# Two-layer trunk with dilated attention, gated mixing and Strassen-Winograd feed-forward

A Trainium2 kernel in Tile, and a series of changes to it. Each change is traced through the code, then its result is given.

The kernel runs two layers over 256 rows of 2048 columns: a fused input projection, dilated attention and a gated mixing branch, an output projection, and a gated feed-forward part whose matrix products use seven Winograd products on quarter blocks. The projection and feed-forward weights arrive by DMA as `raw` tiles, are split by ScalarE and VectorE into a high and a low float32r part, and enter PSUM as three matmuls per product. A Python loop walks a list of items, each with a `prep` and a `run`. Generator jobs, stepped by `run_jobs` against a modelled clock `q.pe`, issue norms, attention, transposes and bank evacuation between the matmuls. Tile adds the semaphores, while the leases, `live`, `held` and the `drain` calls decide the order in which tiles of one tag are first written.

## The inputs

The reference program's inputs, by name, type and shape:

~~~text
x: float32 [1, 256, 2048]
mix_norm: float32 [2, 2048]
w_in: float32 [2, 2048, 7168]
a_ln_g: float32 [2, 8, 128]
a_ln_b: float32 [2, 8, 128]
a_w_s: float32 [2, 8, 128, 128]
a_b_s: float32 [2, 8, 128]
q_norm: float32 [2, 128]
k_norm: float32 [2, 128]
a_out_norm: float32 [2, 1024]
b_out_norm: float32 [2, 1024]
w_out: float32 [2, 2048, 2048]
ffn_norm: float32 [2, 2048]
w_gate: float32 [2, 2048, 5632]
w_up: float32 [2, 2048, 5632]
w_down: float32 [2, 5632, 2048]
~~~

## The kernel

This version passes the check below.

~~~python
from contextlib import ExitStack
import concourse.bass as bass
import concourse.tile as tile
from concourse import mybir
from concourse._compat import with_exitstack
from concourse.masks import make_identity
F32 = mybir.dt.float32
F32R = mybir.dt.float32r
BF16 = mybir.dt.bfloat16
ACTF = mybir.ActivationFunctionType
ALU = mybir.AluOpType
P = 128
D = 2048
SEQ = 256
NT = SEQ // P
DEPTH = 2
KD = D // P
NG = 8
NH = 8
HH = 4
W = 512
D_FF = 5632
NFF = D_FF // W
KFF = D_FF // P
A_WIDTH = 1024
DIL = ((128, 1), (512, 4), (2048, 16))
NQ = len(DIL)
EPS = 1e-6
BIG = 1e30
KC = 4
HK = 2
S_GU = 4
FORMS = ("11", "22", "S1", "S3", "S2", "12", "S4")
SLOTS = 22
PLAIN_RAW, PLAIN_RING = 3, 4
UNIT_RAW, UNIT_RING = 5, 6
CHUNKS = ((4, 4), (4, 4), (3, 2))
MM_NS = 227
FFN_LIMIT = 30000
H_NS = 4000
MARGIN_NS = 800
BACKLOG_NS = 4000
UNIT_NS = 3000
UNITS = 3
WARM = 9
X_NS = 3000
START_NS = 6000
class Queues:
    def __init__(self):
        self.pe = 0.0
        self.at = {"act": 0.0, "dve": 0.0, "pool": 0.0}
        self.chain = 0.0
    def spend(self, engine, ns):
        start = max(self.at[engine], self.chain, self.pe)
        self.at[engine] = start + ns
        self.chain = start + ns + 90
    def spend_pe(self, ns):
        self.pe = max(self.pe, self.chain) + ns
        self.chain = self.pe + 90
    def backlog(self):
        return max(self.at["act"], self.at["dve"]) - self.pe
class Engine:
    def __init__(self, queues, engine, name, cost):
        self._q, self._e, self._name, self._cost = queues, engine, name, cost
    def __getattr__(self, op):
        f = getattr(self._e, op)
        def call(**kw):
            n = 1
            for d in kw["out"].shape[1:]:
                n *= d
            self._q.spend(self._name, self._cost(op, n, kw))
            return f(**kw)
        return call
def act_cost(op, n, kw):
    return 150 + 0.84 * n + (0 if isinstance(kw.get("scale", 1.0), float) else 90)
def dve_cost(op, n, kw):
    if op == "bn_stats":
        n = 128
    return 120 + n * (0.52 if op == "tensor_scalar" else 1.05)
def pool_cost(op, n, kw):
    return 1000
class Lease:
    def __init__(self, q, n):
        self.q, self.free = q, [0.0] * n
    def can(self, n):
        return sum(f <= self.q.pe for f in self.free) >= n
    def take(self, n=1):
        if not self.can(n):
            yield lambda: self.can(n)
        self.free.sort()
        del self.free[:n]
    def give(self, n=1):
        self.free += [self.q.chain] * n
class Raw:
    def __init__(self, srcs, cap):
        self.srcs, self.cap, self.tile = srcs, cap, None
class Item:
    def __init__(self, slots, cap, prep, run):
        self.slots, self.cap, self.prep, self.run = slots, cap, prep, run
        self.early = None
@with_exitstack
def trunk_kernel(ctx: ExitStack, tc: tile.TileContext, aps: dict):
    nc = tc.nc
    PSUM = bass.MemoryType.PSUM
    q = Queues()
    act = Engine(q, nc.scalar, "act", act_cost)
    dve = Engine(q, nc.vector, "dve", dve_cost)
    pool = Engine(q, nc.gpsimd, "pool", pool_cost)
    t2_lease = Lease(q, 2)
    rot_lease = Lease(q, 1)
    sd_lease = Lease(q, 2)
    sc_lease = Lease(q, 1)
    unit_lease = Lease(q, UNITS)
    mm_lease = Lease(q, 4)
    const = ctx.enter_context(tc.tile_pool(name="const", bufs=1))
    gen = ctx.enter_context(tc.tile_pool(name="gen", bufs=SLOTS))
    tmp = ctx.enter_context(tc.tile_pool(name="tmp", bufs=2))
    st_p = ctx.enter_context(tc.tile_pool(name="st_p", bufs=32))
    mm_p = ctx.enter_context(tc.tile_pool(name="mm_p", bufs=4, space=PSUM))
    sc_p = ctx.enter_context(tc.tile_pool(name="sc_p", bufs=1, space=PSUM))
    sd_p = ctx.enter_context(tc.tile_pool(name="sd_p", bufs=2, space=PSUM))
    def slot(shape, dtype, name):
        return gen.tile(list(shape), dtype, tag="g", name=name)
    def t2(name, shape=(P, W), dtype=F32):
        return tmp.tile(list(shape), dtype, tag="t2", name=name)
    def stat(name, shape):
        return st_p.tile(list(shape), F32, tag="st", name=name)
    def side(name, shape=(P, 2, SEQ)):
        return sd_p.tile(list(shape), F32, tag="sd", name=name)
    ident = const.tile([P, P], F32, name="ident")
    mhalf = const.tile([P, 16], F32, name="mhalf")
    junk = const.tile([P, W], BF16, name="junk")
    masks = const.tile([P, NQ, P + SEQ], BF16, name="masks")
    mixg = const.tile([P, DEPTH, KD], F32, name="mixg")
    ffng = const.tile([P, DEPTH, KD], F32, name="ffng")
    aog = const.tile([P, DEPTH, NG], F32, name="aog")
    bog = const.tile([P, DEPTH, NH], F32, name="bog")
    bs = const.tile([P, DEPTH, NG], F32, name="bs")
    xs = [const.tile([P, D], F32, name=f"xs{t}") for t in range(NT)]
    def rsqrt(out, in_, scale, n):
        flat = 1
        for d in n:
            flat *= d
        s = stat("rsq", [P, *n])
        e = mhalf[:, :flat]
        if len(n) == 2:
            e = e.rearrange("p (a b) -> p a b", a=n[0])
        dve.tensor_scalar(out=s, in0=in_, scalar1=scale, scalar2=EPS, op0=ALU.mult, op1=ALU.add)
        pool.tensor_tensor(out=out, in0=s, in1=e, op=ALU.pow)
    def pause(ns):
        q.chain = max(q.chain, q.pe) + ns
        yield
    class Job:
        def __init__(self, steps, limit):
            self.steps = steps
            self.limit = limit
            self.t = q.pe
            self.when = None
        def step(self):
            saved, q.chain = q.chain, self.t
            try:
                self.when = next(self.steps)
            except StopIteration:
                jobs.remove(self)
            self.t, q.chain = q.chain, saved
    jobs = []
    def add(steps, limit=BACKLOG_NS):
        jobs.append(Job(steps, limit))
        jobs.sort(key=lambda job: -job.limit)
    def run_jobs(extra=0):
        for job in list(jobs):
            if job.t + MARGIN_NS <= q.pe and (job.when is None or job.when()):
                if q.backlog() <= job.limit + extra:
                    job.step()
    def drain(ready):
        stuck = 0
        while not ready():
            assert stuck < 2000, "operand is never made"
            stuck += 1
            q.pe += 100
            run_jobs(1000)
    def split_scaled(hi, lo, src, g):
        act.activation(out=hi, in_=src, func=ACTF.Copy, scale=g)
        dve.scalar_tensor_tensor(
            out=lo, in0=src, scalar=g, in1=hi.bitcast(F32), op0=ALU.mult, op1=ALU.subtract)
    def transpose_pair(src_of, c0, name):
        tp = side(name)
        for i in range(2):
            for t in range(NT):
                q.spend_pe(108)
                nc.tensor.transpose(
                    out=tp[:, i, t * P:(t + 1) * P], in_=src_of(t)[:, (c0 + i) * P:(c0 + i + 1) * P],
                    identity=ident)
        return tp
    def quad_T(src_of, put, g_of, name):
        yield from sd_lease.take(2)
        both = slot([P, 2, 4, SEQ], F32R, name)
        hi, lo = both[:, 0], both[:, 1]
        tps = [transpose_pair(src_of, 2 * pr, name + "p") for pr in range(2)]
        yield
        for pr in range(2):
            tp = tps[pr]
            if g_of is None:
                sl = slice(2 * pr, 2 * pr + 2)
                act.activation(out=hi[:, sl, :], in_=tp, func=ACTF.Copy)
                dve.tensor_tensor(
                    out=lo[:, sl, :], in0=tp, in1=hi[:, sl, :].bitcast(F32), op=ALU.subtract)
            else:
                for i in range(2):
                    k = 2 * pr + i
                    split_scaled(hi[:, k, :], lo[:, k, :], tp[:, i, :], g_of(k))
            sd_lease.give()
            if pr == 0:
                yield
        put(hi, lo)
    class Layer:
        pass
    layers = [Layer() for _ in range(DEPTH)]
    for l, L in enumerate(layers):
        L.l = l
        L.xT = {}
        L.fT = {}
        L.aT = {}
        L.bT = {}
        L.hT = {}
        L.kv = {}
        L.kvt = {}
        L.tab_ready = False
    def operand(table):
        def get(kt, t):
            drain(lambda: kt // 4 in table)
            hi, lo = table[kt // 4]
            sl = slice(t * P, (t + 1) * P)
            return hi[:, kt % 4, sl], lo[:, kt % 4, sl]
        return get
    def row_scale(ssq, n, width, name):
        r = const.tile([P, NT], F32, name=name)
        s = stat("rs", [P, NT])
        dve.tensor_reduce(out=s, in_=ssq, axis=mybir.AxisListType.X, op=ALU.add)
        rsqrt(r, s, 1.0 / width, (NT,))
        return r
    def layer_consts(L):
        l = L.l
        yield from pause(9000)
        yield from t2_lease.take(2)
        tabs = slot([P, 2, 4 * SEQ], F32, "tab")
        L.tab = tabs[:, 0, :].rearrange("p (a b t d) -> p a b t d", a=2, b=2, t=NT)
        cs = tabs[:, 1, :2 * NT * P].rearrange("p (j t d) -> p j t d", j=2, t=NT)
        nc.sync.dma_start(out=cs, in_=aps["cs"])
        g = [t2("gn", (P, 2, P)) for _ in range(2)]
        for i, nm in enumerate(("k_norm", "q_norm")):
            nc.sync.dma_start(out=g[i], in_=aps[nm][l].partition_broadcast(P))
        yield from pause(6000)
        for i in range(2):
            for j in range(2):
                for t in range(NT):
                    dve.scalar_tensor_tensor(
                        out=L.tab[:, j, i, t, :], in0=cs[:, j, t, :],
                        scalar=1.0 if i == 0 else -(P ** -0.5), in1=g[i][:, j, :],
                        op0=ALU.mult, op1=ALU.mult)
            t2_lease.give()
            yield
        L.tab_ready = True
        yield from pause(50000)
        ln = slot([P, 2, A_WIDTH], F32, "ln")
        L.lng, L.lnb = ln[:, 0, :], ln[:, 1, :]
        L.wsT = tabs[:, 1, :].rearrange("p (g d) -> p g d", g=NG)
        nc.sync.dma_start(out=L.lng, in_=aps["a_ln_g"][l].partition_broadcast(P))
        nc.sync.dma_start(out=L.lnb, in_=aps["a_ln_b"][l].partition_broadcast(P))
        nc.sync.dma_start(out=L.wsT, in_=aps["a_w_s"][l])
        yield from pause(9000)
        pool.affine_select(
            out=L.wsT, in_=L.wsT, pattern=[[0, NG], [1, P]], compare_op=ALU.is_ge, fill=0.0,
            base=0, channel_multiplier=-1)
    def qk_done(L, pair, first):
        def job(Z):
            yield lambda: hasattr(L, "r")
            ssq = stat("qss", [P, NT, HH])
            for t in range(NT):
                for h in range(HH):
                    act.activation(
                        out=junk[:, :P], in_=Z[t][:, h * P:(h + 1) * P], func=ACTF.Square,
                        scale=L.r[:, t:t + 1], accum_out=ssq[:, t, h:h + 1])
                yield
            f = stat("qf", [P, NT, HH])
            rsqrt(f, ssq, 1.0 / P, (NT, HH))
            yield lambda: L.tab_ready
            yield from rot_lease.take()
            rot = slot([P, 4, W], F32, "rot")
            f2 = stat("qf2", [P, NT, HH])
            for t in range(NT):
                dve.tensor_scalar(
                    out=f2[:, t, :], in0=f[:, t, :], scalar1=L.r[:, t:t + 1], scalar2=None,
                    op0=ALU.mult)
            ro = []
            pns = []
            for t in range(NT):
                pn = rot[:, t, :].rearrange("p (h d) -> p h d", h=HH)
                dve.tensor_tensor(
                    out=pn, in0=Z[t].rearrange("p (h d) -> p h d", h=HH),
                    in1=f2[:, t, :].unsqueeze(2).to_broadcast([P, HH, P]), op=ALU.mult)
                pns.append(pn)
                yield
            mm_lease.give(2)
            for t in range(NT):
                pn = pns[t]
                o = rot[:, NT + t, :].rearrange("p (h d) -> p h d", h=HH)
                A, B = (L.tab[:, j, 0 if first else 1:2, t, :] for j in range(2))
                hf = P // 2
                def each(tab):
                    n = tab.shape[2]
                    return tab.unsqueeze(2).to_broadcast([P, tab.shape[1], HH // tab.shape[1], n])
                def heads(a):
                    return a.rearrange("p (c h) d -> p c h d", c=A.shape[1])
                for a, b in ((0, hf), (hf, 0)):
                    dve.tensor_tensor(
                        out=heads(o[:, :, a:a + hf]), in0=heads(pn[:, :, b:b + hf]),
                        in1=each(B[:, :, a:a + hf]), op=ALU.mult)
                yield
                dve.tensor_tensor(
                    out=heads(pn), in0=heads(pn), in1=each(A), op=ALU.mult)
                dve.tensor_tensor(out=o, in0=o, in1=pn, op=ALU.add)
                ro.append(o.rearrange("p h d -> p (h d)"))
                yield
            yield from sd_lease.take(2)
            if pair not in L.kvt:
                L.kvt[pair] = slot([P, 2, HH, SEQ], F32, "qkT")
            dst = L.kvt[pair][:, 0 if first else 1]
            tps = [transpose_pair(lambda t: ro[t], 2 * pr, "qkp") for pr in range(2)]
            rot_lease.give()
            yield
            for pr in range(2):
                act.activation(out=dst[:, 2 * pr:2 * pr + 2, :], in_=tps[pr], func=ACTF.Copy)
                sd_lease.give()
            if first:
                L.kv[pair, "k"], L.kv[pair, 0] = dst[:, 0:2], dst[:, 2:4]
            else:
                L.kv[pair, 1], L.kv[pair, 2] = dst[:, 0:2], dst[:, 2:4]
        return job
    def v_done(L, half):
        def job(Z):
            vb = slot([P, 2, NT, W], F32, "vb")
            v, b_out = vb[:, 0], vb[:, 1]
            for t in range(NT):
                act.activation(out=v[:, t, :], in_=Z[t], func=ACTF.Copy, scale=L.r[:, t:t + 1])
            mm_lease.give(2)
            left = [HH * NT]
            for pair in (2 * half, 2 * half + 1):
                yield lambda: all((pair, w) in L.kv for w in ("k", 0, 1, 2))
                for h in range(2):
                    for t in range(NT):
                        yield from unit_lease.take()
                        yield from sc_lease.take()
                        add(attn_unit(L, pair, h, t, v, b_out, left), UNIT_NS)
                        yield
            yield lambda: not left[0]
            for t in range(NT):
                act.activation(
                    out=junk, in_=b_out[:, t, :], func=ACTF.Square,
                    accum_out=L.bss[:, t, half:half + 1])
            yield
            if half == 1:
                L.r_b = row_scale(L.bss, 2, 1024, f"rb{L.l}")
            yield from quad_T(
                lambda t: b_out[:, t, :], lambda hi, lo: L.bT.__setitem__(half, (hi, lo)),
                lambda k: bog[:, L.l, half * HH + k:half * HH + k + 1], "bT")
        return job
    def attn_unit(L, pair, h, t, v, b_out, left):
        n = (t + 1) * P
        kT = L.kv[pair, "k"]
        c0 = (pair % 2 * 2 + h) * P
        sp = slot([P, 2, NQ + 1, n], F32, "sp")
        s, p = sp[:, 0], sp[:, 1]
        ps = s[:, NQ, :]
        pT = p[:, NQ, :].rearrange("p (c k) -> p c k", k=P)
        sc = sc_p.tile([P, 2 * W], F32, tag="sc", name="sc")
        sc = sc[:, :NQ * SEQ].rearrange("p (g k) -> p g k", g=NQ)
        for g in range(NQ):
            q.spend_pe(1.67 * n)
            nc.tensor.matmul(
                out=sc[:, g, :n], lhsT=L.kv[pair, g][:, h, t * P:(t + 1) * P], rhs=kT[:, h, :n],
                start=True, stop=True)
        yield
        m = stat("m", [P, 1])
        moff = 0 if t == 0 else P
        dve.tensor_tensor_reduce(
            out=s[:, :NQ, :], in0=sc[:, :, :n], in1=masks[:, :, moff:moff + n], scale=1.0,
            scalar=3.0e38, op0=ALU.add, op1=ALU.min, accum_out=m)
        sc_lease.give()
        lsum = stat("l", [P, 1])
        act.activation(
            out=p[:, :NQ, :], in_=s[:, :NQ, :], func=ACTF.Exp, scale=-1.0, bias=m, accum_out=lsum)
        yield
        dve.tensor_tensor(out=ps, in0=p[:, 0, :], in1=p[:, 1, :], op=ALU.add)
        dve.tensor_tensor(out=ps, in0=ps, in1=p[:, 2, :], op=ALU.add)
        rl = stat("rl", [P, 1])
        dve.reciprocal(out=rl, in_=lsum)
        yield
        yield from sd_lease.take()
        tp = side("pT", (P, t + 1, P))
        for c in range(t + 1):
            q.spend_pe(108)
            nc.tensor.transpose(out=tp[:, c, :], in_=ps[:, c * P:(c + 1) * P], identity=ident)
        yield
        act.activation(out=pT, in_=tp, func=ACTF.Copy)
        sd_lease.give()
        yield
        yield from sd_lease.take()
        o = side("o", (P, P))
        for c in range(t + 1):
            q.spend_pe(214)
            nc.tensor.matmul(
                out=o, lhsT=pT[:, c, :], rhs=v[:, c, c0:c0 + P], start=c == 0, stop=c == t)
        yield
        act.activation(
            out=b_out[:, t, c0:c0 + P], in_=o, func=ACTF.Copy, scale=rl)
        sd_lease.give()
        unit_lease.give()
        left[0] -= 1
    def gv_done(L, blk):
        def job(Z):
            yield from t2_lease.take(2)
            if blk == 0:
                L.vh = slot([P, 2, NT, HH, P], F32, "vh")
            vh = L.vh[:, blk]
            vg = []
            for t in range(NT):
                a = t2("vg")
                act.activation(out=a, in_=Z[t], func=ACTF.Gelu, scale=L.r[:, t:t + 1])
                vg.append(a)
            mm_lease.give(2)
            yield
            mv = stat("mv", [P, NT, HH, 2])
            for t in range(NT):
                for g in range(HH):
                    bst = stat("bst", [P, 6])
                    dve.bn_stats(out=bst, in_=vg[t][:, g * P:(g + 1) * P])
                    dve.bn_aggr(out=mv[:, t, g, :], in_=bst)
                yield
            rstd = stat("rstd", [P, NT, HH])
            rsqrt(rstd, mv[:, :, :, 1], 1.0, (NT, HH))
            yield
            for t in range(NT):
                for g in range(HH):
                    dve.tensor_scalar(
                        out=vh[:, t, g, :], in0=vg[t][:, g * P:(g + 1) * P],
                        scalar1=mv[:, t, g, 0:1], scalar2=rstd[:, t, g:g + 1],
                        op0=ALU.subtract, op1=ALU.mult)
                t2_lease.give()
                yield
                flat = vh[:, t, :, :].rearrange("p h d -> p (h d)")
                sl = slice(blk * W, (blk + 1) * W)
                dve.tensor_tensor(out=flat, in0=flat, in1=L.lng[:, sl], op=ALU.mult)
                dve.tensor_tensor(out=flat, in0=flat, in1=L.lnb[:, sl], op=ALU.add)
                yield
            L.kv["vh", blk] = vh
        return job
    def gu_done(L, blk):
        def job(Z):
            uo = slot([P, 2, NT, HH, P], F32, "uo")
            ug, ao = uo[:, 0], uo[:, 1]
            for t in range(NT):
                act.activation(
                    out=ug[:, t, :, :].rearrange("p h d -> p (h d)"), in_=Z[t], func=ACTF.Gelu,
                    scale=L.r[:, t:t + 1])
            mm_lease.give(2)
            yield lambda: ("vh", blk) in L.kv
            vh = L.kv["vh", blk]
            yield from sd_lease.take(2)
            gts = [side("gt", (P, 2, NT, P)) for pr in range(2)]
            for g in range(HH):
                q.spend_pe(427)
                nc.tensor.matmul(
                    out=gts[g // 2][:, g % 2, :, :], lhsT=L.wsT[:, blk * HH + g, :],
                    rhs=vh[:, :, g, :], start=True, stop=True)
            yield
            for g in range(HH):
                dve.scalar_tensor_tensor(
                    out=ao[:, :, g, :], in0=gts[g // 2][:, g % 2, :, :],
                    scalar=bs[:, L.l, blk * HH + g:blk * HH + g + 1], in1=ug[:, :, g, :],
                    op0=ALU.add, op1=ALU.mult)
                if g % 2:
                    sd_lease.give()
            yield
            rows = [ao[:, t, :, :].rearrange("p h d -> p (h d)") for t in range(NT)]
            for t in range(NT):
                act.activation(
                    out=junk, in_=rows[t], func=ACTF.Square, accum_out=L.ass[:, t, blk:blk + 1])
            yield from quad_T(
                lambda t: rows[t], lambda hi, lo: L.aT.__setitem__(blk, (hi, lo)),
                lambda k: aog[:, L.l, blk * HH + k:blk * HH + k + 1], "aT")
            if blk == 1:
                L.r_a = row_scale(L.ass, 2, 1024, f"ra{L.l}")
        return job
    class Forms:
        def __init__(self, halves, s):
            self.halves, self.s, self.ready = halves, s, set()
        def at(self, f):
            h = self.halves[FORMS.index(f)]
            return h[:, 0, :self.s, :], h[:, 1, :self.s, :]
        def get(self, f, k):
            drain(lambda: f in self.ready)
            hi, lo = self.at(f)
            return hi[:, k, :], lo[:, k, :]
    def form_halves(n, name):
        tiles = [slot([P, 2, 2, 4, P], F32R, name) for _ in range(n // 2)]
        return [t[:, h] for t in tiles for h in range(2)]
    def raw_T(src_of, dst, g_of, name):
        yield from sd_lease.take(2)
        tps = [transpose_pair(src_of, 2 * pr, name) for pr in range(2)]
        yield
        for pr in range(2):
            if g_of is None:
                act.activation(out=dst[:, 2 * pr:2 * pr + 2, :], in_=tps[pr], func=ACTF.Copy)
            else:
                for i in range(2):
                    k = 2 * pr + i
                    act.activation(
                        out=dst[:, k, :], in_=tps[pr][:, i, :], func=ACTF.Copy, scale=g_of(k))
            sd_lease.give()
            yield
    def make_forms(F, xg):
        def quarter(t, h):
            return xg[:, h, :F.s, t * P:(t + 1) * P]
        a11, a12, a21, a22 = quarter(0, 0), quarter(0, 1), quarter(1, 0), quarter(1, 1)
        def split(f, src):
            hi, lo = F.at(f)
            act.activation(out=hi, in_=src, func=ACTF.Copy)
            dve.tensor_tensor(out=lo, in0=src, in1=hi.bitcast(F32), op=ALU.subtract)
            F.ready.add(f)
        split("11", a11)
        yield
        split("22", a22)
        yield
        dve.tensor_tensor(out=a22, in0=a21, in1=a22, op=ALU.add)
        dve.tensor_tensor(out=a21, in0=a11, in1=a21, op=ALU.subtract)
        yield
        split("S1", a22)
        yield
        dve.tensor_tensor(out=a11, in0=a22, in1=a11, op=ALU.subtract)
        split("S3", a21)
        yield
        split("12", a12)
        yield
        split("S2", a11)
        yield
        dve.tensor_tensor(out=a12, in0=a12, in1=a11, op=ALU.subtract)
        split("S4", a12)
    def x_columns(j, ssq, put, g_of, scale_done):
        cols = slice(j * W, (j + 1) * W)
        for t in range(NT):
            act.activation(
                out=junk, in_=xs[t][:, cols], func=ACTF.Square, accum_out=ssq[:, t, j:j + 1])
        yield from put(j, lambda t: xs[t][:, cols], lambda k: g_of(4 * j + k))
        if j == D // W - 1:
            scale_done()
    def put_plain(table, name):
        def put(j, src_of, g_of):
            yield from quad_T(src_of, lambda hi, lo: table.__setitem__(j, (hi, lo)), g_of, name)
        return put
    def put_f(L):
        plain = put_plain(L.fT, "fT")
        def put(j, src_of, g_of):
            if j >= 2:
                yield from plain(j, src_of, g_of)
                return
            if j == 0:
                L.xg = slot([P, 2, 4, SEQ], F32, "xg")
            yield from raw_T(src_of, L.xg[:, j], g_of, "fTp")
            if j == 1:
                L.f_halves = form_halves(8, "fF")
                L.fF = Forms(L.f_halves, S_GU)
                yield from make_forms(L.fF, L.xg)
        return put
    def wout_done(L, j, part):
        def job(Z):
            yield lambda: hasattr(L, "r_" + part)
            cols = slice(j * W, (j + 1) * W)
            r = L.r_a if part == "a" else L.r_b
            for t in range(NT):
                dve.scalar_tensor_tensor(
                    out=xs[t][:, cols], in0=Z[t], scalar=r[:, t:t + 1], in1=xs[t][:, cols],
                    op0=ALU.mult, op1=ALU.add)
            mm_lease.give(2)
            yield
            if part == "a":
                def scale_done():
                    L.r2 = row_scale(L.fss, 4, D, f"r2{L.l}")
                yield from x_columns(j, L.fss, put_f(L), lambda k: ffng[:, L.l, k:k + 1], scale_done)
        return job
    class Chunk:
        def __init__(self, L, j0, n, s):
            self.L, self.j0, self.n, self.s = L, j0, n, s
            self.table, self.F, self.xg = {}, None, None
        def put_h(self, j, src_of):
            i = j - self.j0
            if i >= 2:
                yield from quad_T(
                    src_of, lambda hi, lo: self.table.__setitem__(i, (hi, lo)), None, "hT")
                return
            if i == 0:
                self.xg = slot([P, 2, 4, SEQ], F32, "xg")
            yield from raw_T(src_of, self.xg[:, i], None, "hTp")
            if i == 1:
                s = self.s
                if s < 4:
                    both = slot([P, 2, 2, 4 - s, SEQ], F32R, "hR")
                    rest = self.xg[:, :, s:, :]
                    for h in range(2):
                        act.activation(out=both[:, 0, h], in_=rest[:, h], func=ACTF.Copy)
                        dve.tensor_tensor(
                            out=both[:, 1, h], in0=rest[:, h], in1=both[:, 0, h].bitcast(F32),
                            op=ALU.subtract)
                    yield
                    flat = both.rearrange("p a h k t -> p a (h k) t")
                    self.table["r"] = (flat[:, 0], flat[:, 1])
                F = Forms(form_halves(6, "hF") + [self.L.f_halves[7]], s)
                self.F = F
                yield from make_forms(F, self.xg)
        def form(self, f, k):
            drain(lambda: self.F is not None)
            return self.F.get(f, k)
    def from_table(table, key, k):
        def get(t):
            drain(lambda: key in table)
            hi, lo = table[key]
            return hi[:, k, t * P:(t + 1) * P], lo[:, k, t * P:(t + 1) * P]
        return get
    def gu_bank(L, j, chunk):
        s = {}
        def done(n, t, bank):
            if n == 0:
                yield lambda: hasattr(L, "r2")
                yield from t2_lease.take(1)
                s[t] = t2("s")
                act.activation(out=s[t], in_=bank, func=ACTF.Silu, scale=L.r2[:, t:t + 1])
                mm_lease.give()
                return
            yield lambda: t in s
            dve.scalar_tensor_tensor(
                out=s[t], in0=bank, scalar=L.r2[:, t:t + 1], in1=s[t], op0=ALU.mult, op1=ALU.mult)
            mm_lease.give()
            s["n"] = s.get("n", 0) + 1
            if s["n"] < NT:
                return
            yield from pause(H_NS)
            yield from chunk.put_h(j, lambda t: s[t])
            t2_lease.give(2)
        return done
    def down_bank(L, pair, chunk, last):
        N = layers[L.l + 1] if L.l + 1 < DEPTH else None
        left = {0: NT, 1: NT}
        def done(n, t, bank):
            j = 2 * pair + n
            cols = slice(j * W, (j + 1) * W)
            dve.tensor_tensor(out=xs[t][:, cols], in0=bank, in1=xs[t][:, cols], op=ALU.add)
            mm_lease.give()
            if last and N is None:
                nc.sync.dma_start(out=aps["out"][t * P:(t + 1) * P, cols], in_=xs[t][:, cols])
            left[n] -= 1
            if not last or N is None or left[n]:
                return
            yield
            def scale_done():
                N.r = row_scale(N.xss, 4, D, f"r1{N.l}")
            yield from x_columns(
                j, N.xss, put_plain(N.xT, "xT"), lambda k: mixg[:, N.l, k:k + 1], scale_done)
        return done
    raws, items = [], []
    live = [0]
    n_raw = [0]
    n_prep = [0]
    held = [0]
    def dma_one(r):
        n = sum(src.shape[1] for src in r.srcs)
        r.tile = slot([P, n, W], F32, "raw")
        k = 0
        for src in r.srcs:
            nc.sync.dma_start(out=r.tile[:, k:k + src.shape[1], :], in_=src)
            k += src.shape[1]
        live[0] += 1
    def dma_more():
        while n_raw[0] < len(raws) and live[0] < raws[n_raw[0]].cap:
            dma_one(raws[n_raw[0]])
            n_raw[0] += 1
    def need(r):
        while r.tile is None:
            dma_one(raws[n_raw[0]])
            n_raw[0] += 1
        return r.tile
    def split_w(src, parts=1):
        n = src.shape[1]
        if 2 * n <= 4:
            both = slot([P, 2, n, W], F32R, "w")
            wh, wl = both[:, 0], both[:, 1]
        else:
            wh, wl = slot([P, n, W], F32R, "wh"), slot([P, n, W], F32R, "wl")
        saved, q.chain = q.chain, q.pe
        for k in range(parts):
            sl = slice(k * n // parts, (k + 1) * n // parts)
            act.activation(out=wh[:, sl, :], in_=src[:, sl, :], func=ACTF.Copy)
            dve.tensor_tensor(
                out=wl[:, sl, :], in0=src[:, sl, :], in1=wh[:, sl, :].bitcast(F32), op=ALU.subtract)
        q.chain = saved
        return wh, wl
    def w_sum(out, in0, in1, op):
        saved, q.chain = q.chain, q.pe
        dve.tensor_tensor(out=out, in0=in0, in1=in1, op=op)
        q.chain = saved
    def mm3(out, x, wh, wl, start, stop):
        hi, lo = x
        for n, (a, b) in enumerate(((hi, wh), (hi, wl), (lo, wh))):
            nc.tensor.matmul(
                out=out, lhsT=a, rhs=b, start=start and n == 0, stop=stop and n == 2,
                skip_group_check=True)
    def plain_block(src, kts, operand_of, done, first=None):
        st = {}
        for i in range(0, len(kts), KC):
            r = Raw([src[kts[i] // KC]], PLAIN_RAW)
            raws.append(r)
            for h in range(0, KC, HK):
                def prep(it, parts=1, r=r, h=h):
                    it.w = split_w(need(r)[:, h:h + HK, :], parts)
                    if h + HK == KC:
                        live[0] -= 1
                def run(it, i=i, h=h):
                    if i + h == 0:
                        if first is not None:
                            add(layer_consts(first), 20000)
                        drain(lambda: len(mm_lease.free) >= 2)
                        del mm_lease.free[:2]
                        st["Z"] = [mm_p.tile([P, W], F32, tag="mm", name=f"Z{t}") for t in range(NT)]
                    wh, wl = it.w
                    for k in range(HK):
                        n = i + h + k
                        for t in range(NT):
                            mm3(st["Z"][t], operand_of(kts[n], t), wh[:, k, :], wl[:, k, :],
                                n == 0, n == len(kts) - 1)
                        q.pe += 3 * NT * MM_NS
                        run_jobs()
                    if i + h + HK == len(kts):
                        add(done(st["Z"]))
                items.append(Item(1, PLAIN_RING, prep, run))
    def unit(s, quarter, plains, form, done):
        bank = {}
        b11, b12, b22, b21 = (Raw([quarter(*kn)], UNIT_RAW) for kn in ((0, 0), (0, 1), (1, 1), (1, 0)))
        raws.extend((b11, b12, b22, b21))
        U = {}
        def new_bank(name):
            drain(lambda: mm_lease.free)
            mm_lease.free.pop(0)
            bank[name] = mm_p.tile([P, W], F32, tag="mm", name="C" + name)
        def copy(out, in_):
            saved, q.chain = q.chain, q.pe
            act.activation(out=out, in_=in_, func=ACTF.Copy)
            q.chain = saved
        def early():
            x11, x12, x22 = need(b11), need(b12), need(b22)
            U["e"] = slot([P, s, W], F32, "e")
            live[0] += 1
            w_sum(U["e"], x22, x12, ALU.subtract)
            w_sum(x12, x12, x11, ALU.subtract)
        def p1(it, parts=1):
            it.w = split_w(b11.tile)
            w_sum(b11.tile, U["e"], b11.tile, ALU.add)
        def p5(it, parts=1):
            it.w = split_w(b12.tile)
            live[0] -= 1
        def p6(it, parts=1):
            it.w = split_w(b11.tile)
        def p2(it, parts=1):
            it.w = split_w(need(b21))
            w_sum(b11.tile, b21.tile, b11.tile, ALU.subtract)
            live[0] -= 1
        def p7(it, parts=1):
            it.w = split_w(U["e"])
            live[0] -= 1
        def p3(it, parts=1):
            it.w = split_w(b22.tile)
            live[0] -= 1
        def p4(it, parts=1):
            it.w = split_w(b11.tile)
            live[0] -= 1
        def product(it, f, name, start):
            wh, wl = it.w
            for k in range(s):
                x = form(f, k)
                mm3(bank[name], x, wh[:, k, :], wl[:, k, :], start and k == 0, k == s - 1)
                q.pe += 3 * MM_NS
                run_jobs()
        def r1(it):
            new_bank("1")
            product(it, "11", "1", True)
            new_bank("X")
            copy(bank["X"], bank["1"])
        def r5(it):
            new_bank("Z")
            product(it, "S1", "Z", True)
            U["s5"], U["s3"] = (tmp.tile([P, W], F32, tag="u", name=n) for n in ("s5", "s3"))
            copy(U["s5"], bank["Z"])
        def r6(it):
            product(it, "S2", "X", False)
            new_bank("Y")
            copy(bank["Y"], bank["X"])
        def r2(it):
            product(it, "12", "1", False)
        def r7(it):
            product(it, "S3", "X", False)
            copy(U["s3"], bank["X"])
            def sums():
                dve.tensor_tensor(out=bank["Z"], in0=bank["Z"], in1=U["s3"], op=ALU.add)
                yield lambda: "p3" in U
                yield from pause(0)
                dve.tensor_tensor(out=bank["Y"], in0=bank["Y"], in1=U["s5"], op=ALU.add)
                U["summed"] = True
            add(sums(), FFN_LIMIT)
        def r3(it):
            product(it, "S4", "Y", False)
            U["p3"] = True
        def r4(it):
            product(it, "22", "X", False)
        for p, r in ((p1, r1), (p5, r5), (p6, r6), (p2, r2), (p7, r7), (p3, r3), (p4, r4)):
            items.append(Item(1 if s <= 2 else 2, UNIT_RING, p, r))
        items[-7].early = early
        names = {(0, 0): "1", (1, 0): "Y", (0, 1): "X", (1, 1): "Z"}
        for i, (n, srcs, ops) in enumerate(plains):
            r = Raw(srcs, UNIT_RAW)
            raws.append(r)
            def prep(it, parts=1, r=r):
                it.w = split_w(need(r))
                live[0] -= 1
            def run(it, i=i, n=n, ops=ops):
                wh, wl = it.w
                for t in range(NT):
                    if n == 1:
                        drain(lambda: "summed" in U)
                    for k, op in enumerate(ops):
                        mm3(bank[names[n, t]], op(t), wh[:, k, :], wl[:, k, :], False, k == len(ops) - 1)
                        q.pe += 3 * MM_NS
                        run_jobs()
                    if i >= len(plains) - 2:
                        add(done(n, t, bank[names[n, t]]), FFN_LIMIT)
            items.append(Item(2, UNIT_RING, prep, run))
    for l, L in enumerate(layers):
        L.xss = const.tile([P, NT, 4], F32, name=f"xss{l}")
        L.fss = const.tile([P, NT, 4], F32, name=f"fss{l}")
        L.ass = const.tile([P, NT, 2], F32, name=f"ass{l}")
        L.bss = const.tile([P, NT, 2], F32, name=f"bss{l}")
        kd = list(range(KD))
        order = []
        for half in range(2):
            for pair in range(2):
                order += [qk_done(L, 2 * half + pair, True), qk_done(L, 2 * half + pair, False)]
                if pair == 0:
                    order.append(v_done(L, half))
        for blk in range(2):
            order += [gv_done(L, blk), gu_done(L, blk)]
        for j, done in enumerate(order):
            plain_block(aps["w_in"][l, j], kd, operand(L.xT), done, L if j == 0 else None)
        for j, part in ((0, "b"), (1, "b"), (0, "a"), (1, "a"), (2, "b"), (2, "a"), (3, "b"), (3, "a")):
            kts = list(range(8)) if part == "a" else list(range(8, 16))
            tab = operand(L.aT if part == "a" else L.bT)
            plain_block(
                aps["w_out"][l, j], kts, (lambda kt, t, tab=tab: tab(kt % 8, t)), wout_done(L, j, part))
        j0 = 0
        for ci, (n, s) in enumerate(CHUNKS):
            chunk = Chunk(L, j0, n, s)
            for j in range(j0, j0 + n):
                gate, up = aps["w_gate"][l, j], aps["w_up"][l, j]
                plains = []
                for kt4 in (2, 3):
                    ops = [from_table(L.fT, kt4, k) for k in range(4)]
                    plains += [(0, [gate[kt4]], ops), (1, [up[kt4]], ops)]
                unit(S_GU, lambda k, n, w=(gate, up): w[n][k], plains,
                     lambda f, k, L=L: (drain(lambda: hasattr(L, "fF")), L.fF.get(f, k))[1],
                     gu_bank(L, j, chunk))
            for pair in range(2):
                w = aps["w_down"][l, 2 * pair], aps["w_down"][l, 2 * pair + 1]
                plains = []
                if s < 4:
                    ops = [from_table(chunk.table, "r", k) for k in range(2 * (4 - s))]
                    plains += [(n_, [w[n_][j0 + i][:, s:, :] for i in range(2)], ops) for n_ in range(2)]
                for i in range(2, n):
                    ops = [from_table(chunk.table, i, k) for k in range(4)]
                    plains += [(n_, [w[n_][j0 + i]], ops) for n_ in range(2)]
                unit(s, lambda k, n, w=w, j0=j0, s=s: w[n][j0 + k][:, :s, :], plains, chunk.form,
                     down_bank(L, pair, chunk, ci == len(CHUNKS) - 1))
            j0 += n
    def prep_next(parts=1):
        it = items[n_prep[0]]
        it.prep(it, parts)
        n_prep[0] += 1
        held[0] += it.slots
        if n_prep[0] < len(items) and items[n_prep[0]].early:
            items[n_prep[0]].early()
    def prep_more():
        while n_prep[0] < len(items) and held[0] + items[n_prep[0]].slots <= items[n_prep[0]].cap:
            prep_next()
            dma_more()
    def first_xT(L):
        nc.sync.dma_start(out=mixg, in_=aps["mix_norm"])
        stages = [slot([P, 2, 4, SEQ], F32, "xstage") for _ in range(2)]
        stage = [st[:, h] for st in stages for h in range(2)]
        parts = [(r, k, 1 if n == 0 and k < HK else HK)
                 for n in range(PLAIN_RAW) for r in (raws[n],)
                 for k in ((0, 1, 2) if n == 0 else (0, 2))]
        take = [2] + [1] * 7
        for h in range(KD // 2):
            sl = slice(h % 2 * 2, h % 2 * 2 + 2)
            nc.sync.dma_start(out=stage[h // 2][:, sl, :], in_=aps["xT"][h // 2][:, sl, :])
            for r, k, n in parts[:take[h]]:
                if r.tile is None:
                    r.tile = slot([P, KC, W], F32, "raw")
                    live[0] += 1
                    n_raw[0] += 1
                nc.sync.dma_start(out=r.tile[:, k:k + n, :], in_=r.srcs[0][:, k:k + n, :])
            del parts[:take[h]]
        for j in range(4):
            both = slot([P, 2, 4, SEQ], F32R, "xT")
            hi, lo = both[:, 0], both[:, 1]
            for k in range(4):
                g = mixg[:, 0, 4 * j + k:4 * j + k + 1]
                if j == 0:
                    dve.tensor_scalar(
                        out=hi[:, k, :], in0=stage[j][:, k, :], scalar1=g, scalar2=None, op0=ALU.mult)
                    dve.scalar_tensor_tensor(
                        out=lo[:, k, :], in0=stage[j][:, k, :], scalar=g, in1=hi[:, k, :].bitcast(F32),
                        op0=ALU.mult, op1=ALU.subtract)
                else:
                    split_scaled(hi[:, k, :], lo[:, k, :], stage[j][:, k, :], g)
                if k == 0 and j == 0:
                    prep_next(2)
                elif k % 2 and j < 2 and n_prep[0] < PLAIN_RING:
                    prep_next()
            L.xT[j] = (hi, lo)
            if j:
                yield
    def first_r(L):
        yield from pause(X_NS)
        for t in range(NT):
            nc.sync.dma_start(out=xs[t], in_=aps["x"][t * P:(t + 1) * P, :])
            yield from pause(3000)
        for t in range(NT):
            for j in range(4):
                act.activation(
                    out=junk, in_=xs[t][:, j * W:(j + 1) * W], func=ACTF.Square,
                    accum_out=L.xss[:, t, j:j + 1])
            yield
        L.r = row_scale(L.xss, 4, D, "r10")
        yield from pause(12000)
        for dst, nm in ((ffng, "ffn_norm"), (aog, "a_out_norm"), (bog, "b_out_norm"),
                        (bs, "a_b_s"), (masks, "masks")):
            nc.sync.dma_start(out=dst, in_=aps[nm])
    with tc.manual_schedule():
        nc.vector.memset(junk, 0.0)
        act.activation(out=mhalf, in_=junk[:, :16], func=ACTF.Copy)
        nc.vector.memset(mhalf, -0.5)
        warm = side("warm", (P, W))
        for _ in range(WARM):
            nc.tensor.matmul(out=warm, lhsT=junk[:, :P], rhs=junk, start=True, stop=True)
        make_identity(nc, ident)
        load = first_xT(layers[0])
        next(load)
        q.pe = max(q.at["act"], q.at["dve"]) - START_NS
        q.chain = q.pe
        add(load, 20000)
        add(first_r(layers[0]), 20000)
        for n, it in enumerate(items):
            if n:
                held[0] -= items[n - 1].slots
            prep_more()
            dma_more()
            it.run(it)
        drain(lambda: not jobs)
def _lay_w(a):
    import numpy as np
    l, k, n = a.shape
    a = a.reshape(l, k // (P * KC), KC, P, n // W, W)
    return np.ascontiguousarray(a.transpose(0, 4, 1, 3, 2, 5))
def _in_order():
    u, gv, q, k, v = 0, NG, 2 * NG, 2 * NG + NQ * NH, 2 * NG + (NQ + 1) * NH
    order = []
    for half in range(2):
        for pair in range(2):
            h = half * HH + pair * 2
            for base in (k, q, q + NH, q + 2 * NH):
                order += [base + h, base + h + 1]
            if pair == 0:
                order += [v + half * HH + i for i in range(HH)]
    for blk in range(2):
        for base in (gv, u):
            order += [base + blk * HH + i for i in range(HH)]
    return order
def _constants():
    import ml_dtypes
    import numpy as np
    f = np.float32
    pos = np.arange(SEQ, dtype=f)
    inv = f(1.0) / (f(10000.0) ** (np.arange(0, P, 2, dtype=f) / f(P)))
    ang = (pos[:, None] * inv[None, :]).astype(f)
    cos, sin = np.cos(ang).astype(f), np.sin(ang).astype(f)
    cs = np.stack([np.concatenate([cos, cos], 1), np.concatenate([-sin, sin], 1)])
    cs = np.ascontiguousarray(cs.reshape(2, NT, P, P).transpose(2, 0, 1, 3))
    d = np.arange(SEQ)[:, None] - np.arange(SEQ)[None, :]
    m = np.stack([(d >= 0) & (d % r == 0) & (d <= w) for w, r in DIL], 1)
    m = np.where(m, f(0), f(BIG))
    m = np.concatenate([m[:P, :, :P], m[P:, :, :]], 2)
    return cs, m.astype(ml_dtypes.bfloat16)
def kernel(**inputs):
    import numpy as np
    import concourse.bacc as bacc
    from concourse.bass_utils import run_bass_kernel_spmd
    a = {k: np.asarray(v) for k, v in inputs.items()}
    x = a["x"].reshape(SEQ, D)
    def per_row(g):
        return np.ascontiguousarray(g.reshape(DEPTH, -1, P).transpose(2, 0, 1))
    def with_swap(g):
        h = P // 2
        return np.ascontiguousarray(
            np.stack([g, np.concatenate([g[:, h:], g[:, :h]], 1)], 1)).reshape(DEPTH, 2 * P)
    cs, masks = _constants()
    arrays = {
        "x": np.ascontiguousarray(x),
        "xT": np.ascontiguousarray(x.T.reshape(4, 4, P, SEQ).transpose(0, 2, 1, 3)),
        "mix_norm": per_row(a["mix_norm"]),
        "ffn_norm": per_row(a["ffn_norm"]),
        "a_out_norm": per_row(a["a_out_norm"]),
        "b_out_norm": per_row(a["b_out_norm"]),
        "a_b_s": per_row(a["a_b_s"]),
        "a_ln_g": a["a_ln_g"].reshape(DEPTH, A_WIDTH),
        "a_ln_b": a["a_ln_b"].reshape(DEPTH, A_WIDTH),
        "a_w_s": np.ascontiguousarray(a["a_w_s"].transpose(0, 3, 1, 2)),
        "q_norm": with_swap(a["q_norm"]),
        "k_norm": with_swap(a["k_norm"]),
        "w_in": _lay_w(
            a["w_in"].reshape(DEPTH, D, -1, P)[:, :, _in_order(), :].reshape(DEPTH, D, -1)),
        "w_out": _lay_w(a["w_out"]),
        "w_gate": _lay_w(a["w_gate"]),
        "w_up": _lay_w(a["w_up"]),
        "w_down": _lay_w(a["w_down"]),
        "cs": cs,
        "masks": masks,
    }
    nc = bacc.Bacc("TRN2", target_bir_lowering=False, num_devices=1)
    aps, feed = {}, {}
    for name, arr in arrays.items():
        feed[f"in_{name}"] = arr
        aps[name] = nc.dram_tensor(
            f"in_{name}", arr.shape, mybir.dt.from_np(arr.dtype), kind="ExternalInput").ap()
    aps["out"] = nc.dram_tensor("out_0", (SEQ, D), F32, kind="ExternalOutput").ap()
    with tile.TileContext(nc) as tc:
        trunk_kernel(tc, aps)
    res = run_bass_kernel_spmd(nc, [feed], core_ids=[0])
    return res.results[0]["out_0"].reshape(1, SEQ, D)
~~~

## The check

Each version is built for the chip and then run in the instruction-level simulator with its race detector on. The run must end, and the outputs must be finite and agree with the reference within bounds. A version can fail by a data race (a PSUM bank conflict among them), a semaphore race, a deadlock, NaN or inf, wrong values, a read of memory that it has not written, or a refusal by the build. The simulator fills memory that was never written with NaN and refuses most reads of bytes that still belong to an earlier tile. Tile gives a tile its slot at its first write; tiles of one tag take their slots in the order in which the code first writes them, while other ready work may be reordered; a deadlock over slots is found when the kernel is built.

## Change 1, to the kernel above

~~~diff
--- before.py
+++ after.py
@@ -131,6 +131,7 @@
     mhalf = const.tile([P, 16], F32, name="mhalf")
     junk = const.tile([P, W], BF16, name="junk")
     masks = const.tile([P, NQ, P + SEQ], BF16, name="masks")
+    cs = const.tile([P, 2, NT, P], F32, name="cs")
     mixg = const.tile([P, DEPTH, KD], F32, name="mixg")
     ffng = const.tile([P, DEPTH, KD], F32, name="ffng")
     aog = const.tile([P, DEPTH, NG], F32, name="aog")
@@ -192,11 +193,12 @@
                     out=tp[:, i, t * P:(t + 1) * P], in_=src_of(t)[:, (c0 + i) * P:(c0 + i + 1) * P],
                     identity=ident)
         return tp
-    def quad_T(src_of, put, g_of, name):
+    def quad_T(src_of, put, g_of, name, free=lambda: None):
         yield from sd_lease.take(2)
         both = slot([P, 2, 4, SEQ], F32R, name)
         hi, lo = both[:, 0], both[:, 1]
         tps = [transpose_pair(src_of, 2 * pr, name + "p") for pr in range(2)]
+        free()
         yield
         for pr in range(2):
             tp = tps[pr]
@@ -592,11 +594,11 @@
         def __init__(self, L, j0, n, s):
             self.L, self.j0, self.n, self.s = L, j0, n, s
             self.table, self.F, self.xg = {}, None, None
-        def put_h(self, j, src_of):
+        def put_h(self, j, src_of, free):
             i = j - self.j0
             if i >= 2:
                 yield from quad_T(
-                    src_of, lambda hi, lo: self.table.__setitem__(i, (hi, lo)), None, "hT")
+                    src_of, lambda hi, lo: self.table.__setitem__(i, (hi, lo)), None, "hT", free)
                 return
             if i == 0:
                 self.xg = slot([P, 2, 4, SEQ], F32, "xg")
@@ -796,7 +798,8 @@
         def r5(it):
             new_bank("Z")
             product(it, "S1", "Z", True)
-            U["s5"], U["s3"] = (tmp.tile([P, W], F32, tag="u", name=n) for n in ("s5", "s3"))
+            sc = sc_p.tile([P, 2 * W], F32, tag="sc", name="us")
+            U["s5"], U["s3"] = sc[:, :W], sc[:, W:]
             copy(U["s5"], bank["Z"])
         def r6(it):
             product(it, "S2", "X", False)
@@ -940,6 +943,7 @@
         for t in range(NT):
             nc.sync.dma_start(out=xs[t], in_=aps["x"][t * P:(t + 1) * P, :])
             yield from pause(3000)
+        nc.sync.dma_start(out=cs, in_=aps["cs"])
         for t in range(NT):
             for j in range(4):
                 act.activation(
~~~

The change loads a constant `cs` tile in `first_r`, gives `quad_T` and `put_h` a `free` callback, and moves `s5` and `s3` from SBUF into one PSUM tile of tag `sc`. Two things are to be checked: whether every call of `put_h` supplies the arguments its new signature requires, and whether the additions in `sums` read their operands from memories that one VectorE instruction may combine.

The signature is now `def put_h(self, j, src_of, free):`, with no default for `free`. Its only call, in `gu_bank`, is still `yield from chunk.put_h(j, lambda t: s[t])`, one argument short, so it raises a Python error once reached. That point lies after the `n == 1` banks are done. Their `run` first executes `drain(lambda: "summed" in U)`, and `U["summed"]` is set only after both additions of `sums`. The additions are therefore met first.

`bank["Z"]` is a tile of `mm_p`, opened with `space=PSUM`. `r5` now takes `sc` from `sc_p`, also PSUM, so `U["s5"]` and `U["s3"]` are its two 2 KiB halves. `r7` queues `sums`, whose first instruction has `in0=bank["Z"], in1=U["s3"]`: two tensor inputs, both in PSUM.

The Trainium skill, page "PSUM — Partial Sum Buffer", allows a VectorE instruction one tensor input from PSUM. Given two, the chip reads the second as zeros and reports no error, so `s3` would drop out of the sum. The build refuses this instruction in `sums`.

Verdict: the build refuses it.

Result: the version was refused by the build.

~~~text
AssertionError: tensor_tensor: in0 and in1 cannot both be in PSUM; an instruction reads at most one non-scalar input from PSUM (copy one to SBUF first)
  line 175, in run_jobs: job.step()
  line 163, in step: self.when = next(self.steps)
  line 814, in sums: dve.tensor_tensor(out=bank["Z"], in0=bank["Z"], in1=U["s3"], op=ALU.add)
  line 72, in call: return f(**kw)
~~~

## Change 2, to the kernel above

~~~diff
--- before.py
+++ after.py
@@ -131,6 +131,7 @@
     mhalf = const.tile([P, 16], F32, name="mhalf")
     junk = const.tile([P, W], BF16, name="junk")
     masks = const.tile([P, NQ, P + SEQ], BF16, name="masks")
+    cs = const.tile([P, 2, NT, P], F32, name="cs")
     mixg = const.tile([P, DEPTH, KD], F32, name="mixg")
     ffng = const.tile([P, DEPTH, KD], F32, name="ffng")
     aog = const.tile([P, DEPTH, NG], F32, name="aog")
@@ -245,8 +246,6 @@
         yield from t2_lease.take(2)
         tabs = slot([P, 2, 4 * SEQ], F32, "tab")
         L.tab = tabs[:, 0, :].rearrange("p (a b t d) -> p a b t d", a=2, b=2, t=NT)
-        cs = tabs[:, 1, :2 * NT * P].rearrange("p (j t d) -> p j t d", j=2, t=NT)
-        nc.sync.dma_start(out=cs, in_=aps["cs"])
         g = [t2("gn", (P, 2, P)) for _ in range(2)]
         for i, nm in enumerate(("k_norm", "q_norm")):
             nc.sync.dma_start(out=g[i], in_=aps[nm][l].partition_broadcast(P))
@@ -940,6 +939,7 @@
         for t in range(NT):
             nc.sync.dma_start(out=xs[t], in_=aps["x"][t * P:(t + 1) * P, :])
             yield from pause(3000)
+        nc.sync.dma_start(out=cs, in_=aps["cs"])
         for t in range(NT):
             for j in range(4):
                 act.activation(
~~~

The change makes `cs` a constant tile loaded once in `first_r`, and removes the per-layer view of `tabs` and its load from `layer_consts`. Two things are to be checked: whether the load of `cs` is issued before `layer_consts` first reads it, and whether the enlarged `const` pool fits in a partition of SBUF beside `gen`, `tmp` and `st_p`.

`first_r` is queued before the item loop, and `layer_consts` by the first item's `run`; both carry limit 20000. `first_r` issues the load after three pauses of 3000. `layer_consts` reads `cs[:, j, t, :]` after pauses of 9000 and 6000. Each resumption adds `MARGIN_NS` = 800 and up to one `q.pe` step of 3 * 2 * 227 = 1362. Counted from their first steps, which fall in the same `run_jobs` call, that puts the load within 3 × 5162 = 15486 and the read no sooner than 15000 + 1600 = 16600. The load is issued first, and Tile makes the read wait for it.

For space, the tiles that `const` held already take 21248 bytes, each padded to a multiple of 32, or 20.75 KiB, of which `xs` is 16 KiB. `gen` takes 22 × 8 KiB = 176 KiB, `tmp` 8 KiB for tags `t2` and `u`, and `st_p` 32 × 64 bytes = 2 KiB: 206.75 KiB. The new `cs` adds 2 × 2 × 128 × 4 bytes = 2 KiB, making 208.75.

Dropping the view of `tabs` returns nothing, because `gen` keeps 22 slots. The Trainium skill, page "SBUF — State Buffer", gives about 208 KiB usable. `st_p`, the last SBUF pool opened, needs 2 KiB and finds at most 1.25.

Verdict: the build refuses it.

Result: the version was refused by the build.

~~~text
ValueError: Not enough space for pool "st_p" with 2 kb per partition, max_allocated=0 in MemoryType.SB. There was 1.09375 kb per partition left
  Pool allocated at kernel.py:118
  line 1052, in kernel: trunk_kernel(tc, aps)
~~~

## Change 3, to the kernel above

~~~diff
--- before.py
+++ after.py
@@ -131,6 +131,7 @@
     mhalf = const.tile([P, 16], F32, name="mhalf")
     junk = const.tile([P, W], BF16, name="junk")
     masks = const.tile([P, NQ, P + SEQ], BF16, name="masks")
+    cs = const.tile([P, 2, NT, P], F32, name="cs")
     mixg = const.tile([P, DEPTH, KD], F32, name="mixg")
     ffng = const.tile([P, DEPTH, KD], F32, name="ffng")
     aog = const.tile([P, DEPTH, NG], F32, name="aog")
@@ -245,8 +246,6 @@
         yield from t2_lease.take(2)
         tabs = slot([P, 2, 4 * SEQ], F32, "tab")
         L.tab = tabs[:, 0, :].rearrange("p (a b t d) -> p a b t d", a=2, b=2, t=NT)
-        cs = tabs[:, 1, :2 * NT * P].rearrange("p (j t d) -> p j t d", j=2, t=NT)
-        nc.sync.dma_start(out=cs, in_=aps["cs"])
         g = [t2("gn", (P, 2, P)) for _ in range(2)]
         for i, nm in enumerate(("k_norm", "q_norm")):
             nc.sync.dma_start(out=g[i], in_=aps[nm][l].partition_broadcast(P))
@@ -505,9 +504,10 @@
     def form_halves(n, name):
         tiles = [slot([P, 2, 2, 4, P], F32R, name) for _ in range(n // 2)]
         return [t[:, h] for t in tiles for h in range(2)]
-    def raw_T(src_of, dst, g_of, name):
+    def raw_T(src_of, dst, g_of, name, free=lambda: None):
         yield from sd_lease.take(2)
         tps = [transpose_pair(src_of, 2 * pr, name) for pr in range(2)]
+        free()
         yield
         for pr in range(2):
             if g_of is None:
@@ -529,22 +529,17 @@
             dve.tensor_tensor(out=lo, in0=src, in1=hi.bitcast(F32), op=ALU.subtract)
             F.ready.add(f)
         split("11", a11)
-        yield
         split("22", a22)
-        yield
         dve.tensor_tensor(out=a22, in0=a21, in1=a22, op=ALU.add)
         dve.tensor_tensor(out=a21, in0=a11, in1=a21, op=ALU.subtract)
         yield
         split("S1", a22)
-        yield
+        split("12", a12)
         dve.tensor_tensor(out=a11, in0=a22, in1=a11, op=ALU.subtract)
-        split("S3", a21)
-        yield
-        split("12", a12)
+        dve.tensor_tensor(out=a12, in0=a12, in1=a11, op=ALU.subtract)
         yield
         split("S2", a11)
-        yield
-        dve.tensor_tensor(out=a12, in0=a12, in1=a11, op=ALU.subtract)
+        split("S3", a21)
         split("S4", a12)
     def x_columns(j, ssq, put, g_of, scale_done):
         cols = slice(j * W, (j + 1) * W)
@@ -796,7 +791,8 @@
         def r5(it):
             new_bank("Z")
             product(it, "S1", "Z", True)
-            U["s5"], U["s3"] = (tmp.tile([P, W], F32, tag="u", name=n) for n in ("s5", "s3"))
+            sc = sc_p.tile([P, 2 * W], F32, tag="sc", name="us")
+            U["s5"], U["s3"] = sc[:, :W], sc[:, W:]
             copy(U["s5"], bank["Z"])
         def r6(it):
             product(it, "S2", "X", False)
@@ -940,6 +936,7 @@
         for t in range(NT):
             nc.sync.dma_start(out=xs[t], in_=aps["x"][t * P:(t + 1) * P, :])
             yield from pause(3000)
+        nc.sync.dma_start(out=cs, in_=aps["cs"])
         for t in range(NT):
             for j in range(4):
                 act.activation(
~~~

The change loads `cs` once into a constant tile, gives `raw_T` an optional callback, reorders `make_forms`, and puts `s5` and `s3` in a PSUM tile of tag `sc`. Two things are to be checked: whether the single `sc` slot is free whenever `r5` or `attn_unit` first writes it, and whether the additions in `sums` take operands that VectorE can read together.

`sc_p` has one slot, and `attn_unit` reads its `sc` last in `tensor_tensor_reduce`. A layer's first `r5` follows the `w_out` items, which drain on `L.bT` keys 0 and 1. Each key is put only after `yield lambda: not left[0]`, where `left` starts at HH * NT = 8 and falls at the end of each unit, so all 16 units are past their reads. The tile taken by `r5` is last read in `sums`, and every unit has `n == 1` plains, which drain on `"summed"`. The next `r5` is a later item, and the next layer's `attn_unit` jobs stem from later items, so the slot is free for each of them.

`bank["Z"]` is a tile of `mm_p`, and `U["s3"]` is now `sc[:, W:]` of `sc_p`; both pools have `space=PSUM`. After `r7` fills `s3`, the first instruction of `sums` is `dve.tensor_tensor(out=bank["Z"], in0=bank["Z"], in1=U["s3"], op=ALU.add)`.

VectorE may take only one tensor input from PSUM; given two, it reads the second as zeros, without an error. The addition of `U["s5"]` to `bank["Y"]` has the same fault but comes after it. The build refuses the first one.

Verdict: the build refuses it.

Result: the version was refused by the build.

~~~text
AssertionError: tensor_tensor: in0 and in1 cannot both be in PSUM; an instruction reads at most one non-scalar input from PSUM (copy one to SBUF first)
  line 175, in run_jobs: job.step()
  line 163, in step: self.when = next(self.steps)
  line 807, in sums: dve.tensor_tensor(out=bank["Z"], in0=bank["Z"], in1=U["s3"], op=ALU.add)
  line 72, in call: return f(**kw)
~~~

## Change 4, to the kernel above

~~~diff
--- before.py
+++ after.py
@@ -529,22 +529,17 @@
             dve.tensor_tensor(out=lo, in0=src, in1=hi.bitcast(F32), op=ALU.subtract)
             F.ready.add(f)
         split("11", a11)
-        yield
         split("22", a22)
-        yield
         dve.tensor_tensor(out=a22, in0=a21, in1=a22, op=ALU.add)
         dve.tensor_tensor(out=a21, in0=a11, in1=a21, op=ALU.subtract)
         yield
         split("S1", a22)
-        yield
+        split("12", a12)
         dve.tensor_tensor(out=a11, in0=a22, in1=a11, op=ALU.subtract)
-        split("S3", a21)
-        yield
-        split("12", a12)
+        dve.tensor_tensor(out=a12, in0=a12, in1=a11, op=ALU.subtract)
         yield
         split("S2", a11)
-        yield
-        dve.tensor_tensor(out=a12, in0=a12, in1=a11, op=ALU.subtract)
+        split("S3", a21)
         split("S4", a12)
     def x_columns(j, ssq, put, g_of, scale_done):
         cols = slice(j * W, (j + 1) * W)
~~~

The change reorders the splits and in-place sums of `make_forms` and groups them into three steps instead of eight. Two things are to be checked: whether each quarter of `xg` holds the value its form needs when `split` reads it, and whether every form enters `F.ready` only after its halves are written, and before a product's `drain` gives up.

`split("11", a11)` and `split("22", a22)` run on untouched quarters. Then `a22` becomes a21 + a22 for S1, and `a21` becomes a11 - a21 for S3, while `a11` is still original. In the second step `split("12", a12)` precedes both writes that follow: `a11` becomes S1 - a11 for S2, and `a12` becomes a12 - S2 for S4. The last step splits S2, S3 and S4, with nothing overwritten in between. All seven forms therefore receive the same sums as in the version it starts from.

`split` calls `F.ready.add(f)` after issuing the writes of `hi` and `lo`, and `get` returns a form only once it is in `ready`; Tile orders the matmul after those writes. The form tiles are first written through 11, S1, 12 and S4, which keeps their order. In either version `xg` and every form tile are live together at S4, so the grouping adds no slot to what tag `g` must hold there.

A split of 512 elements costs about 1420 modelled ns and a sum about 750, so each of the three steps takes about 4300, plus a margin of 800. `drain` advances `q.pe` by 100 up to 2000 times, 200000 ns in all, while the modelled backlog shrinks. The roughly 15300 ns of forms fit well inside that.

Verdict: it passes the check.

Result: the version passed the check.

## Change 5, to the kernel above

~~~diff
--- before.py
+++ after.py
@@ -758,22 +758,22 @@
             x11, x12, x22 = need(b11), need(b12), need(b22)
             U["e"] = slot([P, s, W], F32, "e")
             live[0] += 1
-            w_sum(U["e"], x22, x12, ALU.subtract)
-            w_sum(x12, x12, x11, ALU.subtract)
+            w_sum(U["e"], x12, x11, ALU.subtract)
+            w_sum(x12, x22, x12, ALU.subtract)
         def p1(it, parts=1):
             it.w = split_w(b11.tile)
-            w_sum(b11.tile, U["e"], b11.tile, ALU.add)
+            w_sum(b11.tile, b12.tile, b11.tile, ALU.add)
         def p5(it, parts=1):
-            it.w = split_w(b12.tile)
+            it.w = split_w(U["e"])
             live[0] -= 1
         def p6(it, parts=1):
             it.w = split_w(b11.tile)
         def p2(it, parts=1):
-            it.w = split_w(need(b21))
-            w_sum(b11.tile, b21.tile, b11.tile, ALU.subtract)
+            w_sum(b11.tile, need(b21), b11.tile, ALU.subtract)
+            it.w = split_w(b21.tile)
             live[0] -= 1
         def p7(it, parts=1):
-            it.w = split_w(U["e"])
+            it.w = split_w(b12.tile)
             live[0] -= 1
         def p3(it, parts=1):
             it.w = split_w(b22.tile)
~~~

The change swaps which of `U["e"]` and `b12` holds each weight difference, and moves the subtraction in `p2` ahead of its split. Two things are to be checked: whether each product from `p1` to `p4` still splits the weight combination its form requires after the in-place sums, and whether each decrement of `live[0]` still matches the last use of a raw or sum tile.

`early` now writes b12 - b11 into `U["e"]` first and then overwrites `b12` with b22 - b12, so both subtractions read the original `b12`. `p1` splits the untouched `b11` for form 11, then makes it (b22 - b12) + b11. `p5` splits `U["e"]`, b12 - b11, for S1, and `p6` splits the new `b11` for S2. `p2` overwrites `b11` with b21 minus that value, after `p6` has split it, and then splits the unmodified `b21` for form 12. `p7` splits `b12`, now b22 - b12, for S3; `p3` splits `b22` for S4, and `p4` splits `b11` for form 22. Every product receives the same combination, formed by the same operations.

For the counts, four `dma_one` calls and `early` raise `live[0]` by 5; `p5`, `p2`, `p7`, `p3` and `p4` lower it by 5. `U["e"]` has no reader after `p5`, since `p7` now splits `b12`. `b21` ends with its split in `p2`, `b12` at `p7`, `b22` at `p3` and `b11` at `p4`. Each decrement stands at a last use, and one of the equal 8 KiB slots falls free at the same items as before.

Verdict: it passes the check.

Result: the version passed the check.
